# A change to a kernel

A Trainium2 kernel in Tile. Each change is traced through the code before it is run; then its result is given, and at the end why.

## The inputs

From the reference program:

~~~python
D_MODEL = 1024
BATCH = 1
SEQ = 256
DEPTH = 1
CHUNK = 64
N_HEADS_A = 4
HEAD_DIM_A = 64
WIDTH_A = N_HEADS_A * 2 * HEAD_DIM_A
Q_BLOCK = 128
N_HEADS_B = 8
HEAD_DIM_B = 64
WIDTH_B = N_HEADS_B * HEAD_DIM_B
N_PREV_CHUNKS = 8
REL_CLIP = 128
IN_COLS = 3 * WIDTH_A + 3 * WIDTH_B + 2 * D_MODEL
N_EXPERTS = 32
TOP_K = 4
D_FF = 1024
SWIGLU_ALPHA = 1.702
SWIGLU_LIMIT = 7.0
EXPERT_BLOCK = 128
DEEPNORM_ALPHA = (2 * DEPTH) ** 0.25
DEEPNORM_BETA = (8 * DEPTH) ** -0.25
LN_EPS = 1e-5
kernel_name = "hybrid_diffattn_chunkband_moe_deepnorm"
_drawn_inputs = setup_inputs
def setup_inputs(seed: int = 0) -> dict:
    key = jax.random.key(seed)
    ks = jax.random.split(key, 24)
    L, D, E, F = DEPTH, D_MODEL, N_EXPERTS, D_FF
    nrm = lambda k, shape: jax.random.normal(k, shape, jnp.float32)
    col_scale = np.ones((IN_COLS,), np.float32)
    col_scale[2 * WIDTH_A:3 * WIDTH_A] = DEEPNORM_BETA
    col_scale[3 * WIDTH_A + 2 * WIDTH_B:3 * WIDTH_A + 3 * WIDTH_B] = DEEPNORM_BETA
    return {
        "x": nrm(ks[0], (BATCH, SEQ, D)),
        "ln_in_g": 1.0 + 0.05 * nrm(ks[1], (D,)),
        "ln_in_b": 0.02 * nrm(ks[2], (D,)),
        "w_in": nrm(ks[3], (L, D, IN_COLS)) * (D ** -0.5) * jnp.asarray(col_scale),
        "b_gate": 0.02 * nrm(ks[4], (L, 2 * D)),
        "lambda_q1": 0.1 * nrm(ks[5], (L, HEAD_DIM_A)),
        "lambda_k1": 0.1 * nrm(ks[6], (L, HEAD_DIM_A)),
        "lambda_q2": 0.1 * nrm(ks[7], (L, HEAD_DIM_A)),
        "lambda_k2": 0.1 * nrm(ks[8], (L, HEAD_DIM_A)),
        "subln_w": 1.0 + 0.05 * nrm(ks[9], (L, 2 * HEAD_DIM_A)),
        "rel_bias": 0.1 * nrm(ks[10], (L, N_HEADS_B, 2 * REL_CLIP + 1)),
        "w_branch_a": nrm(ks[11], (L, WIDTH_A, D)) * (WIDTH_A ** -0.5) * DEEPNORM_BETA,
        "w_branch_b": nrm(ks[12], (L, WIDTH_B, D)) * (WIDTH_B ** -0.5) * DEEPNORM_BETA,
        "w_out": nrm(ks[13], (L, D, D)) * (D ** -0.5) * DEEPNORM_BETA,
        "ln1_g": 1.0 + 0.05 * nrm(ks[14], (L, D)),
        "ln1_b": 0.02 * nrm(ks[15], (L, D)),
        "w_router": nrm(ks[16], (L, D, E)) * (D ** -0.5),
        "b_router": 0.01 * nrm(ks[17], (L, E)),
        "w_exp_in": nrm(ks[18], (L, E, D, 2 * F)) * (D ** -0.5) * DEEPNORM_BETA,
        "b_exp_in": 0.01 * nrm(ks[19], (L, E, 2 * F)),
        "w_exp_out": nrm(ks[20], (L, E, F, D)) * (F ** -0.5) * DEEPNORM_BETA,
        "b_exp_out": 0.01 * nrm(ks[21], (L, E, D)),
        "ln2_g": 1.0 + 0.05 * nrm(ks[22], (L, D)),
        "ln2_b": 0.02 * nrm(ks[23], (L, D)),
    }
def setup_inputs(seed=0):
    import zlib
    import numpy as np
    out = dict(_drawn_inputs(seed))
    spreads = {}
    factors = {'b_gate': 8.0,
     'lambda_q1': 200.0,
     'lambda_k1': 4.376,
     'lambda_q2': 5.276,
     'lambda_k2': 7.898,
     'subln_w': 5.985,
     'rel_bias': 8.0,
     'w_branch_b': 3.266,
     'b_router': 21.388,
     'b_exp_in': 26.34,
     'b_exp_out': 8.0,
     'ln2_b': 2.913}
    for name, (base, spread) in spreads.items():
        noise = np.random.default_rng([zlib.crc32(name.encode()), seed]).standard_normal(out[name].shape)
        drawn = base * np.exp(spread * noise) if base else spread * noise
        out[name] = __import__('jax').numpy.asarray(drawn.astype(out[name].dtype))
    for name, factor in factors.items():
        out[name] = (out[name] * factor).astype(out[name].dtype)
    return out
~~~

## The kernel

This version passes the check below. Parts that the changes do not touch are left out, as marked.

~~~python
import math
from contextlib import ExitStack
import concourse.bass as bass
import concourse.tile as tile
from concourse import mybir
from concourse.masks import make_identity
from concourse._compat import with_exitstack
F32 = mybir.dt.float32
F32R = mybir.dt.float32r
BF16 = mybir.dt.bfloat16
I32 = mybir.dt.int32
AF = mybir.ActivationFunctionType
# ... lines 13 to 15 left out
PSUM = bass.MemoryType.PSUM
DRAM = bass.MemoryType.DRAM
P = 128
D = 1024
S = 256
NT = S // P
KC = D // P
HA = 4
HB = 8
DH = 64
NE = 32
FF = 1024
CAP = 64
HALF_CAP = 32
# ... lines 30 to 33 left out
ALPHA = 2.0 ** 0.25
# ... lines 35 to 46 left out
):
    nc = tc.nc
    V, A, G, T = nc.vector, nc.scalar, nc.gpsimd, nc.tensor
    const = ctx.enter_context(tc.tile_pool(name="const", bufs=1))
# ... lines 51 to 53 left out
    keep = ctx.enter_context(tc.tile_pool(name="keep", bufs=1))
    late = es_late.enter_context(tc.tile_pool(name="late", bufs=1, side="right"))
    heads = es_heads.enter_context(tc.tile_pool(name="heads", bufs=1, side="right"))
    early = es_early.enter_context(tc.tile_pool(name="early", bufs=1, side="right"))
    ps = ctx.enter_context(tc.tile_pool(name="ps", bufs=1, space=PSUM))
    n_bank = dict.fromkeys(("sc", "po", "mm", "tr"), 0)
    def bank(shape, name, tag):
        n_bank[tag] += 1
        return ps.tile(shape, F32, name=name, tag=f"{tag}{n_bank[tag] % 2}")
# ... lines 63 to 65 left out
    def turn_by_turn(shape, name):
        n_turn[0] += 1
        return keep.tile(shape, F32, name=name, tag=f"f{n_turn[0] % 4}")
# ... lines 69 to 83 left out
    def rsqrt_eps(pool, var, shape, name):
        ve = pool.tile(shape, F32, name=f"{name}_ve", tag="rs_ve", bufs=2)
        V.tensor_scalar(ve, var, LN_EPS, None, op0=ALU.add)
        r = pool.tile(shape, F32, name=f"{name}_r", tag="rs_r", bufs=2)
        pows.append(G.tensor_tensor(r, ve, nhalf[:, :shape[1]], op=ALU.pow))
        return r
    def ln_stats(halves, name, done=0):
        st = const.tile([P, 2, 6], F32, name=f"{name}_st", tag="ln_st", bufs=2)
        for j in range(2):
            V.bn_stats(st[:, j, :], halves[j])
        mv = const.tile([P, 2], F32, name=f"{name}_mv", tag="ln_mv", bufs=2)
        V.bn_aggr(mv, st)
        return mv[:, 0:1], rsqrt_eps(const, mv[:, 1:2], [P, 1], name)
    def ln_apply(halves, mu, r, g, b, dst):
        for j in range(2):
            c = slice(j * 512, (j + 1) * 512)
            V.scalar_tensor_tensor(dst[:, c], halves[j], mu, g[j], op0=ALU.subtract, op1=ALU.mult)
        for j in range(2):
            c = slice(j * 512, (j + 1) * 512)
            last = V.scalar_tensor_tensor(dst[:, c], dst[:, c], r, b[j], op0=ALU.mult, op1=ALU.add)
# ... lines 104 to 106 left out
    def split(hi, lo, src):
        A.copy(hi, src)
        return V.tensor_tensor(lo, src, hi, op=ALU.subtract)
# ... lines 110 to 112 left out
    F_TAGS = (keep, ("f0", 1), ("f1", 1))
    def split_w(src, name, tags=W_TAGS, eng=V):
# ... lines 115 to 117 left out
        for k in range(0, n, step):
            part = src[:, k:k + step, :]
            hi, lo = [tags[0].tile(list(part.shape), F32R, name=f"{name}_{k}_{i}", tag=t, bufs=bufs)
                      for i, (t, bufs) in enumerate(tags[1:])]
            A.copy(hi, part)
            (eng[k // step % len(eng)] if isinstance(eng, tuple) else eng).tensor_tensor(lo, part, hi, op=ALU.subtract)
            got += [(hi[:, i, :], lo[:, i, :]) for i in range(step)]
        return got
    def mm3(dst, a, b, first, last):
        T.matmul(dst, a[0], b[0], start=first, stop=False)
        T.matmul(dst, a[0], b[1], start=False, stop=False)
# ... lines 129 to 135 stand in the diff
        pw = ps.tile([P, P], F32, name="warm", tag=tag)
        for _ in range(n):
            T.matmul(pw, ident, ident, start=True, stop=True)
    head = ExitStack()
    head.enter_context(tc.manual_schedule(engines={ET.PE, ET.DVE, ET.Activation, ET.Pool, ET.SP}))
    xt = [turn_by_turn([P, D], f"x{t}") for t in range(NT)]
    gb_in = early.tile([4, 512], F32, name="gb_in", tag="obs")
    nc.sync.dma_start(xt[0], x[0, 0:P, :])
    nc.sync.dma_start(gb_in[0:2, :], ln_in_g.rearrange("(j c) -> j c", j=2))
    nc.sync.dma_start(gb_in[2:4, :], ln_in_b.rearrange("(j c) -> j c", j=2))
# ... lines 146 to 167 stand in the diff
    V.memset(nhalf, -0.5)
    V.memset(ones_row, 1.0)
    A.activation(ones_row, ones_row, AF.Exp, scale=0.0)
    stay_warm(8)
    sel = late.tile([4, 4, P], F32R, name="sel", tag="hT_lo")
    V.tensor_copy(sel, ident[0:4, 0:4, None].to_broadcast([4, 4, P]))
    gbs = [late.tile([4, 512], F32R, name=f"gbs{i}", tag=f"mg{i}") for i in range(2)]
    split(*gbs, gb_in)
    gb = [[bank([P, 512], f"gb_in{i}{j}", ("sc", "po")[i]) for j in range(2)] for i in range(2)]
# ... lines 177 to 180 left out
    stay_warm(8)
    hT = (const.tile([P, KC, S], F32R, name="hT_hi", tag="h1"), late.tile([P, KC, S], F32R, name="hT_lo", tag="hT_lo"))
    stats = [ln_stats(two(xt[0]), "ln0_0")]
    def centre(t, j):
        c = slice(j * 512, (j + 1) * 512)
        V.scalar_tensor_tensor(hr[t][j], xt[t][:, c], stats[t][0], gb[0][j], op0=ALU.subtract, op1=ALU.mult)
    def finish(t, j):
        V.scalar_tensor_tensor(hr[t][j], hr[t][j], stats[t][1], gb[1][j], op0=ALU.mult, op1=ALU.add)
    def turn(t, kk):
        pt = bank([P, 4, P], f"ht{t}_{kk}", "tr")
        for j in range(4):
            T.transpose(pt[:, j, :], hr[t][kk][:, j * P:(j + 1) * P], ident)
        hi, lo_ = [h[:, kk * 4:kk * 4 + 4, t * P:(t + 1) * P] for h in hT]
        A.copy(hi, pt)
        return lambda: V.tensor_tensor(lo_, pt, hi, op=ALU.subtract)
    pm_va = [bank([P, 512], f"pR2_{t}", "mm") for t in range(NT)]
    ws = {}
    def rows_part(t, k2):
        for a, b in ((0, 0), (1, 0), (0, 1)):
            for k in range(k2, k2 + 2):
                T.matmul(pm_va[t], hT[a][:, k, t * P:(t + 1) * P], ws[k2][k % 2][b],
                         start=(k == 0 and a == 0 and b == 0), stop=(k == KC - 1 and b == 1))
# ... lines 203 to 228 left out
    qa = early.tile([P, HA, S], F32, name="qa")
    ka = early.tile([P, HA, S], F32, name="ka")
    def first_split(u):
        w, c = ((w_qa, 0), (w_ka, 1))[u // 4]
        return split_w(w[:, :, u % 4 * P:(u % 4 + 1) * P], f"w{c}_{u % 4}", (A_TAGS, B_TAGS, W_TAGS, W_TAGS)[u % 4])
    def first_mm(u, ws):
        if u % 2 == 0:
            pm_first.append(bank([P, 2, S], f"pT{u // 4}_{u}", "mm"))
        for k in range(KC):
            mm3(pm_first[-1][:, u % 2, :], ws[k], [h[:, k, :] for h in hT], k == 0, k == KC - 1)
# ... lines 239 to 245 left out
    for t in range(NT):
        evac(t, va[:, t, :], pm_va[t])
    for u in range(4):
        fs.append(first_split(u + 2))
        first_mm(u, fs[u])
    bg = const.tile([P, 16], F32, name="bg")
# ... lines 252 to 257 stand in the diff
    V.tensor_copy(ext[:, 0:256], rb[:, 255::-1])
    V.tensor_copy(ext[:, 256:384], rb[:, 0:1].to_broadcast([HB, 128]))
    V.tensor_scalar(sub08, subw, 1.0 - LAM_INIT, None, op0=ALU.mult)
    lp = early.tile([1, 2, DH], F32, name="lp")
    V.tensor_tensor(lp, lamv[:, 0::2, :], lamv[:, 1::2, :], op=ALU.mult)
    ls = early.tile([1, 2], F32, name="ls")
    V.tensor_reduce(ls, lp, axis=AX.X, op=ALU.add)
    le = early.tile([1, 2], F32, name="le")
    A.activation(le, ls, AF.Exp)
    l1 = early.tile([1, 1], F32, name="l1")
    V.tensor_tensor(l1, le[:, 0:1], le[:, 1:2], op=ALU.subtract)
# ... lines 269 to 281 stand in the diff
        pt = bank([1, 2, NE], "rows_ps", "tr")
        for i in range(2):
            for k in range(KC):
                T.matmul(pt[:, i, :], g1p[:, i * KC + k:i * KC + k + 1], wr[:, k, :],
                         start=(k == 0), stop=(k == KC - 1))
        V.tensor_scalar(row[:, 0, :], pt[:, 0, :], -1.0, None, op0=ALU.mult)
        V.tensor_tensor(row[:, 1, :], pt[:, 1, :], br, op=ALU.add)
    def small_3():
        pt = bank([P, 2, NE], "rows_all", "tr")
        T.matmul(pt, ones_row, row, start=True, stop=True)
# ... lines 292 to 294 left out
    ones_f = early.tile([P, P], F32, name="ones_f", tag="osq")
# ... lines 296 to 302 left out
    V.scalar_tensor_tensor(ndist, dist, -1.0, dist, op0=ALU.mult, op1=ALU.min)
    bias_a = early.tile([P, HA, S], F32, name="bias_a")
    for h in range(HA):
        V.tensor_scalar(bias_a[:, h, :], ndist, 2.0 ** (-8.0 * (h + 1) / HA), None, op0=ALU.mult)
    V.memset(bias_a[0:64, :, 192:256], NEG)
    ext_d = dram.tile([HB, 384], F32, name="ext_d")
    bias_b = early.tile([P, HB, S], F32, name="bias_b")
# ... lines 310 to 344 left out
    def take(u):
# ... lines 346 to 353 left out
        else:
            for j in range(2):
                n = (c - 6) * 4 + i - 1 + j
                A.activation(gates(c - 6)[:, i - 1 + j, :], pm_of[c][:, j, :], AF.Identity if c == 9 else AF.Sigmoid,
                             bias=bg[:, n:n + 1])
# ... lines 359 to 373 left out
    class Probabilities:
# ... lines 375 to 379 left out
        def multiply(self, qT, kT, j0, hb, kind):
            t, n = self.t, self.n
            pm = [bank([P, hb, n], f"{self.name}_s{t}_{j0}_{c}", kind) for c in range(2)]
# ... lines 383 to 387 left out
        def less_max(self, j0, hb):
            t, n, pm = self.t, self.n, self.pm.pop(j0)
            if self.pr is None:
                if t == 0:
                    both = turn_by_turn([P, 2, 4, n], f"{self.name}_p{t}")
# ... lines 393 to 406 left out
        def sums(self):
            self.rs = early.tile([P, 2, 4], F32, name=f"{self.name}_rs{self.t}", tag="rsum", bufs=2)
# ... lines 409 to 436 left out
    def values_a(t):
        po = bank([P, HA, P], f"oa{t}", "po")
# ... lines 439 to 456 left out
        pt = bank([P, HA, P], f"oaT_ps{t}", "tr")
# ... lines 458 to 460 left out
        V.tensor_scalar(full, pt, sub08, None, op0=ALU.mult)
# ... lines 462 to 479 left out
    def values_b(t):
        po = bank([P, 4, P], f"ob{t}", "po")
# ... lines 482 to 504 left out
        11: [lambda: pb[1].multiply(qb(), kb(), 0, 2, "po"), lambda: pb[0].exps(0, 4)],
        12: [lambda: finish_a(1), lambda: pb[1].less_max(0, 2), lambda: divide_b(0)],
        13: [lambda: pb[1].multiply(qb(), kb(), 2, 2, "sc"), lambda: pb[1].exps(0, 2)],
# ... lines 508 to 516 left out
    for _ in range(5):
# ... lines 518 to 545 left out
    mid = ctx.enter_context(tc.tile_pool(name="mid", bufs=1))
    ring_b = ctx.enter_context(tc.tile_pool(name="ring_b", bufs=2))
    wo = [load_rows(w_out[0], i * 512, f"wo{i}", ring_a) for i in range(2)]
    g1_b = [mid.tile([P, 512], F32, name=f"g1_{n}", tag=f"t{4 + n}") for n in range(2)]
    b1_b = [mid.tile([P, 512], F32, name=f"b1_{n}", tag=f"t{6 + n}") for n in range(2)]
# ... lines 551 to 554 left out
    mgT = ([late.tile([P, 4, S], F32R, name=f"mgT_hi{i}", tag=f"mg{i}") for i in range(2)],
           [mgT_lo[:, i * 4:i * 4 + 4, :] for i in range(2)])
    for i in range(0, KC, 2):
        for b, (w, oT) in enumerate(((wba, oaT), (wbb, obT))):
            ws = split_w(w[:, :, i * P:(i + 2) * P], f"wb{b}_{i}")
            pm = bank([P, 2, S], f"br{i}_{b}", "mm")
# ... lines 561 to 567 left out
        V.tensor_tensor(full, full, g, op=ALU.add)
# ... lines 569 to 571 left out
    r1 = [keep.tile([P, D], F32, name=f"r1_{t}", tag=f"f{2 + t}") for t in range(NT)]
    pm = [[bank([P, 512], f"mo{t}_{n}", ("po", "sc")[n]) for t in range(NT)] for n in range(2)]
    def w_out_part(n, t, kk, ws):
        first, last = ((0, KC - 1), (4 + 2 * t, 3))[n]
        for k in range(kk, kk + len(ws)):
            mm3(pm[n][t], [m[k // 4][:, k % 4, t * P:(t + 1) * P] for m in mgT], ws[k - kk], k == first, k == last)
    def residual(n, t):
        c = slice(n * 512, (n + 1) * 512)
        V.scalar_tensor_tensor(r1[t][:, c], hr[t][n], ALPHA, pm[n][t], op0=ALU.mult, op1=ALU.add)
    slots = const.tile([P, 2, CAP], F32, name="slots")
    G.iota(slots, pattern=[[0, 2], [1, CAP]], base=1, channel_multiplier=0, allow_small_or_imprecise_dtypes=True)
    sel_be = const.tile([3 * NE, NE], BF16, name="sel_be")
    for i in range(3):
        V.tensor_copy(sel_be[i * NE:(i + 1) * NE, :], ident[i * NE:(i + 1) * NE, i * NE:(i + 1) * NE])
    alpha_id = const.tile([P, P], F32, name="alpha_id", tag="alpha_id")
    V.tensor_scalar(alpha_id, ident, ALPHA, None, op0=ALU.mult)
# ... lines 588 to 592 left out
    key_add = mid.tile([NE, NE], F32, name="key_add")
# ... lines 594 to 596 left out
    own_index = mid.tile([NE, 1], F32, name="own_index")
    G.iota(own_index, pattern=[[0, 1]], base=0, channel_multiplier=1, allow_small_or_imprecise_dtypes=True)
    place = mid.tile([NE, NE], F32, name="place")
# ... lines 600 to 603 left out
    by_place = mid.tile([NE, NE], F32, name="by_place")
    counts = mid.tile([NE, 1], F32, name="counts")
    sel_pl = mid.tile([3 * NE, NE], BF16, name="sel_pl")
    meta = mid.tile([1, NE + 1], I32, name="meta")
    room = mid.tile([1, NE + 1], F32, name="room")
    G.iota(room[:, 0:NE].rearrange("p (a b) -> p a b", b=2), pattern=[[0, NE // 2], [CAP - HALF_CAP, 2]], base=HALF_CAP,
           channel_multiplier=0, allow_small_or_imprecise_dtypes=True)
    G.memset(room[:, 0:1], float(CAP))
    G.memset(room[:, SECOND:SECOND + 1], float(CAP + HALF_CAP))
    G.memset(room[:, NE - 1:NE], float(HALF_CAP))
    cnt_pl = mid.tile([1, NE], I32, name="cnt_pl")
    top = const.tile([P, NT, 8], F32, name="top")
    first = const.tile([P, NT, 8], F32, name="first")
    V.memset(first, 3e38)
# ... lines 618 to 634 stand in the diff
    def choose(t):
        V.max(top[:, t, :], lg[:, t, :])
        V.tensor_copy(first[:, t, 0:4], top[:, t, 0:4])
        rep = const.tile([P, NE], F32, name=f"rep{t}", tag="rep", bufs=2)
        V.match_replace(rep, first[:, t, :], lg[:, t, :], 3e38)
        V.tensor_scalar(mask[:, t, :], rep, 3e38, None, op0=ALU.is_equal)
        V.tensor_scalar(mask_f[:, t, :], rep, 3e38, None, op0=ALU.is_equal)
    def ranks(t):
# ... lines 643 to 645 left out
        V.scalar_tensor_tensor(rank[:, t, :], pr[:, t, :], 1.0, mask_f[:, t, :], op0=ALU.add, op1=ALU.mult)
    def gate_exp(t):
        nmax = const.tile([P, 1], F32, name=f"nmax{t}", tag="nmax", bufs=2)
        V.tensor_scalar(nmax, top[:, t, 0:1], -1.0, None, op0=ALU.mult)
        ex = const.tile([P, NE], F32, name=f"ex{t}", tag="ex", bufs=2)
        A.activation(ex, lg[:, t, :], AF.Exp, bias=nmax)
        return ex
    def gate_values(t, ex):
        V.tensor_tensor(ex, ex, mask_f[:, t, :], op=ALU.mult)
        sm = const.tile([P, 1], F32, name=f"gs{t}", tag="gs", bufs=2)
        V.tensor_reduce(sm, ex, axis=AX.X, op=ALU.add)
        rs = const.tile([P, 1], F32, name=f"gr{t}", tag="gr", bufs=2)
        V.reciprocal(rs, sm)
# ... lines 659 to 689 stand in the diff
    ws1 = {4: split_w(wo_src(1, 4), "wo1_4", F_TAGS)}
    for kk in range(0, KC, 2):
        for k in range(2):
            for t in range(NT):
                w_out_part(0, t, kk + k, ws[kk][k:k + 1])
        if kk < 4:
            ws[kk + 4] = split_w(wo_src(0, kk + 4), f"wo0_{kk + 4}")
        else:
            ws1[kk - 4] = split_w(wo_src(1, kk - 4), f"wo1_{kk - 4}")
        if kk == 0:
            parts = const.tile([P, 2, 2, 512], F32R, name="wo1_6", tag="h1")
            split(parts[:, 0], parts[:, 1], wo_src(1, 6))
# ... lines 702 to 768 stand in the diff
    n_piece = [0]
    def piece(name):
        n_piece[0] += 1
        return wslot(order[(n_piece[0] - 1) % len(order)], name)
    be = keep.tile([3 * NE, 2 * FF], BF16, name="be", tag="f0")
    G.dma_start(be, be_d.rearrange("i (e a) c -> (i e) (a c)", e=NE))
    def width(pos):
        return CAP if pos < N_FIXED or (pos % 2 and pos < NE - 1) else HALF_CAP
    def room_of(pos):
        return width(pos) + (HALF_CAP if pos == SECOND else 0)
    def nth(pos):
        if pos == NE - 1:
            return NE - N_FIXED
        return (pos - 1) // 2 if width(pos) == CAP else 14 + pos // 2
# ... lines 783 to 787 left out
    def of_expert(w, e):
        return w[0, e] if isinstance(e, int) else w[0, bass.ds(e, 1)].rearrange("o r c -> (o r) c")
    def load_in(pos, e, tiles=None):
        w1 = []
        src = of_expert(w_exp_in, e).rearrange("(i p k) f -> i p k f", p=P, k=2)
        for i in range(4):
            w = (tiles[i] if tiles else piece(f"w1_{pos}_{i}")).rearrange("p (k f) -> p k f", k=2)
            nc.sync.dma_start(w, src[i])
            w1.append(w)
        return w1
    def load_out(pos, e, tiles=None):
        w2 = []
        src = of_expert(w_exp_out, e).rearrange("(i q p k) c -> i p q k c", q=2, p=P, k=2)
        for i in range(2):
            w = (tiles[i] if tiles else piece(f"w2_{pos}_{i}")).rearrange("p (q k c) -> p q k c", q=2, k=2)
# ... lines 803 to 811 left out
    def last_norm():
        rest = const.tile([3 * NE, P], F32, name="gb2_rest", tag="alpha_id")
        part = const.tile([3 * NE, P], BF16, name="gb2_part", tag="wrg")
# ... lines 815 to 826 left out
    def arrange(step):
        if step == 0:
            own = mid.tile([NE, 1], F32, name="key")
            V.tensor_tensor(keys[:, 1, :], keys[:, 0, :], ident[0:NE, 0:NE], op=ALU.mult)
            V.tensor_reduce(own, keys[:, 1, :], axis=AX.X, op=ALU.add)
            V.tensor_scalar(keys[:, 1, :], keys[:, 0, :], own, None, op0=ALU.is_gt)
            V.tensor_reduce(own, keys[:, 1, :], axis=AX.X, op=ALU.add)
            V.tensor_scalar(by_place, place, own, None, op0=ALU.is_equal)
        if step == 1:
            po = ps.tile([3 * NE, 3, NE], F32, name="order_ps", tag="tr1")
            T.matmul(po[0:1, 0, :], own_index, by_place, start=True, stop=True)
            V.tensor_copy(meta[:, 0:NE], po[0:1, 0, :])
            for i in range(3):
                T.matmul(po[i * NE:(i + 1) * NE, 1, :], ident[0:NE, 0:NE], by_place, start=True, stop=True)
            V.tensor_copy(sel_pl, po[:, 1, :])
            T.matmul(po[0:1, 2, :], counts, by_place, start=True, stop=True)
            V.tensor_copy(cnt_pl, po[0:1, 2, :])
            V.tensor_tensor(keys[0:1, 2, :], po[0:1, 2, :], room[:, 0:NE], op=ALU.is_gt)
            V.tensor_reduce(room[:, NE:], keys[0:1, 2, :], axis=AX.X, op=ALU.add)
            V.tensor_copy(meta[:, NE:], room[:, NE:])
        if step == 2:
            pt = ps.tile([NE, 2, NT, P], F32, name="tables", tag="tr0")
            for i, table in enumerate((rank, gate)):
                for t in range(NT):
                    T.transpose(pt[:, i, t, :], table[:, t, :], ident)
            A.copy(rankT, pt[:, 0])
            A.copy(gateT, pt[:, 1])
        if step == 3:
            pt = ps.tile([P, 2, NT, NE], F32, name="tables_pl", tag="tr1")
            for i, table in enumerate((rankT, gateT)):
                for t in range(NT):
                    T.matmul(pt[:, i, t, :], table[:, t, :], by_place, start=True, stop=True)
            V.tensor_copy(rank[:, :, N_FIXED:], pt[:, 0, :, N_FIXED:])
            V.tensor_copy(gate[:, :, N_FIXED:], pt[:, 1, :, N_FIXED:])
# ... lines 861 to 872 left out
    def onehots(pos, base, w, rk, tag="t6"):
        oh = mid.tile([P, NT, w], F32, name=f"oh{pos}_{base}", tag=tag)
# ... lines 875 to 882 left out
    def gather_rows(pos, base, w, oh):
        n = D * w // P
        px = ps.tile([P, n], F32, name=f"px{pos}_{base}", tag="tr0")
# ... lines 886 to 890 left out
    def gathered(pos, base, px):
        xr = keep.tile(list(px.shape), F32, name=f"xr{pos}_{base}", tag="t0")
        A.copy(xr, px)
        return xr
    def scatter_matrix(pos, base, og, st):
        pst = ps.tile([P, NT, P], F32, name=f"pst{pos}_{base}", tag="tr0")
        for t in range(NT):
            T.transpose(pst[:, t, :], og[:, t], ident)
        V.tensor_copy(st, pst)
    def gather_T(pos, base, w, xr, xe=None):
        n = P // w
        m = KC // n
        pt = ps.tile([P, m, P], F32, name=f"pxt{pos}_{base}", tag="tr0")
        xv = xr.rearrange("r (i p j) -> r i j p", p=P, j=2)
        for q in range(m):
            T.transpose(pt[:, q, :], xv[:, q // 2, q % 2, :], ident)
        if xe is None:
            xe = keep.tile([P, KC, w], F32, name=f"xe{pos}_{base}", tag="t1")
        A.copy(xe.rearrange("p (n m) s -> p n m s", n=n), pt.rearrange("p m (n s) -> p n m s", n=n))
        return xe
    def spread(i):
        pb = ps.tile([P, 512], F32, name=f"gb2_{i}", tag="tr0")
# ... lines 913 to 915 left out
        A.copy((g2, b2)[i // 2][i % 2], pb)
    def gemm1(pos, base, w, xe, w1, before=None):
        n = P // w
        c = FF // n
        if w == CAP:
            gu = [ps.tile([P, c], F32, name=f"gu{pos}_{base}_{i}", tag=f"mm{i}") for i in range(2)]
        else:
            both = ps.tile([P, 2, c], F32, name=f"gu{pos}_{base}", tag=f"mm{0 if base else pos % 2}")
            gu = [both[:, i, :] for i in range(2)]
        def add(lhsT, rows, first, last):
            if w == CAP:
                for i in range(2):
                    for q in range(n):
                        T.matmul(gu[i][q * w:(q + 1) * w, :], lhsT, rows[:, i, q * c:(q + 1) * c], start=first, stop=last)
            else:
                for q in range(n):
                    T.matmul(both[q * w:(q + 1) * w], lhsT, rows[:, :, q * c:(q + 1) * c], start=first, stop=last)
        def biases(first):
            sel = sel_be if pos < N_FIXED else sel_pl
            add(sel[:, pos:pos + 1].to_broadcast([3 * NE, w]), be.rearrange("p (i f) -> p i f", i=2), first, not first)
        late_biases = pos == 0 and base == 0
        if not late_biases:
            biases(True)
# ... lines 939 to 945 stand in the diff
        return gu
    def act(pos, base, gu, both=None, sg=None):
        c = gu[0].shape[-1]
        if both is None:
            both = keep.tile([P, 2, c], F32, name=f"a{pos}_{base}", tag="f1")
            sg = keep.tile([P, c], F32, name=f"sg{pos}_{base}", tag="t2")
        g, u = both[:, 0, :], both[:, 1, :]
        V.tensor_scalar(g, gu[0], SW_LIMIT, None, op0=ALU.min)
        A.activation(sg, g, AF.Sigmoid, scale=SW_ALPHA)
        V.tensor_scalar(u, gu[1], SW_LIMIT, -SW_LIMIT, op0=ALU.min, op1=ALU.max)
        V.scalar_tensor_tensor(u, u, 1.0, g, op0=ALU.add, op1=ALU.mult)
        V.tensor_tensor(u, u, sg, op=ALU.mult)
        return u
    def act_T(pos, base, w, a, aT=None):
        m = KC * w // P
        pt = ps.tile([P, m, P], F32, name=f"pt{pos}_{base}", tag="tr0" if base else "tr1")
        av = a.rearrange("r (q p j) -> r q j p", p=P, j=2)
        for q in range(m):
            T.transpose(pt[:, q, :], av[:, q // 2, q % 2, :], ident)
        if aT is None:
            aT = keep.tile([P, m, P], F32, name=f"aTe{pos}_{base}", tag="t3")
        A.copy(aT, pt)
        return aT
    def gemm2(pos, base, w, aT, w2):
        py = ps.tile([P, 512], F32, name=f"py{pos}_{base}", tag="tr0" if base else "tr1")
        for i in range(2):
            for m in range(4):
                q, j = (m // 2, m % 2) if w == CAP else (m % 2, m // 2)
                f = 2 * i + q
                lhsT = aT[:, 2 * q + j, i * w:(i + 1) * w] if w == CAP else aT[:, j, f * w:(f + 1) * w]
                for n in range(2):
                    r = n * 64 + (0 if w == CAP else q * w)
                    T.matmul(py[r:r + w, :], lhsT, w2[i][:, q, j, n * 512:(n + 1) * 512],
                             start=(i == 0 and (m == 0 or w < CAP and m < 2)),
                             stop=(i == 1 and (m == 3 or w < CAP and m > 1)))
        return py
# ... lines 982 to 992 stand in the diff
            own = keep.tile([P, D], F32, name=f"own{pos}_{base}", tag="f2")
            self.both = own[:, 0:512].rearrange("p (i c) -> p i c", i=2)
            self.y = own[:, 0:512]
            self.og = own[:, 512:768].rearrange("p (t s) -> p t s", t=NT)
            self.st = own[:, 768:1024].rearrange("p (t s) -> p t s", t=NT)
            more = mid.tile([P, 512], F32, name=f"more{pos}_{base}", tag="t7")
            self.xe = more[:, 0:256].rearrange("p (k s) -> p k s", k=KC)
            self.aT = more[:, 0:256].rearrange("p (j s) -> p j s", j=2)
            self.sg = more[:, 256:512]
        def gather(self):
            rk = shifted(*self.at)
            oh = onehots(*self.at, HALF_CAP, rk)
            gated(self.at[0], HALF_CAP, rk, self.og)
            self.xr = gather_rows(*self.at, HALF_CAP, oh)
        def turn(self):
            gather_T(*self.at, HALF_CAP, self.xr, self.xe)
        def first(self, w1):
            self.a = act(*self.at, gemm1(*self.at, HALF_CAP, self.xe, w1), self.both, self.sg)
        def second(self, w2):
            scatter_matrix(*self.at, self.og, self.st)
            py = gemm2(*self.at, HALF_CAP, act_T(*self.at, HALF_CAP, self.a, self.aT), w2)
            A.copy(self.y, py)
        def add(self):
            scatter(self.st, self.y)
    BRANCHING = [ET.PE, ET.Activation, ET.DVE, ET.SP]
    def beyond():
        again = [piece(f"again{i}") for i in range(4)]
        with tc.If(n_beyond > 0, preferred_fallthrough_block=False):
            for pos in range(NE):
# ... lines 1022 to 1026 left out
                with ExitStack() as nest:
                    for base in bases:
                        nest.enter_context(tc.If(n_e > base, preferred_fallthrough_block=False))
                        e = expert(pos)
                        block = Further(pos, base)
                        block.gather()
                        block.turn()
# ... lines 1034 to 1039 stand in the diff
    rankT = keep.tile([NE, NT, P], F32, name="rankT", tag="t3")
    y_of = keep.tile([P, 2, 512], F32, name="y", tag="f3")
# ... lines 1042 to 1049 stand in the diff
        w1, w2 = load(pos)
        if pos:
            results(y_of[:, (pos - 1) % 2], py)
        if not more:
            beyond()
            g2 = two(keep.tile([P, D], F32, name="g2", tag="f2"))
# ... lines 1056 to 1063 stand in the diff
            if not more and 0 < k < 5:
                spread(k - 1)
        gu = gemm1(pos, 0, w, xe, w1, before)
        a = act(pos, 0, gu)
        if pos == SECOND:
# ... lines 1069 to 1075 stand in the diff
            output_biases()
            last_norm()
        scatter_matrix(pos, 0, og, st_of[:, pos % 2])
        aT = act_T(pos, 0, w, a)
        if more:
            xe = gather_T(pos + 1, 0, width(pos + 1), xr)
        if pos + 1 == SECOND:
            block = Further(SECOND, CAP)
            block.gather()
        py = gemm2(pos, 0, w, aT, w2)
        if pos + 1 == SECOND:
            block.turn()
        if pos == SECOND:
# ... lines 1089 to 1095 stand in the diff
            r = slice(n * 64, n * 64 + 64)
            T.matmul(acc[t][n], st[r, t, :], y[r, :], start=False, stop=True)
    r2 = piece("r2")[:, 0:2 * D].rearrange("p (t n c) -> p t n c", t=NT, n=2)
# ... lines 1099 to 1105 stand in the diff
    def finished(t, n):
        V.scalar_tensor_tensor(r2[:, t, n], r2[:, t, n], m[t][1], b2[n], op0=ALU.mult, op1=ALU.add)
    def store(t, n, eng=nc.sync):
        eng.dma_start(out[0, t * P:(t + 1) * P, n * 512:(n + 1) * 512], r2[:, t, n])
    normal_on_pool(r2[:, 0, 0], acc[0][0], m[0], g2[0], b2[0], "ln2_shift")
    centred(0, 1)
    centred(1, 0)
# ... lines 1113 to 1116 left out
    store(0, 0, A)
# ... lines 1118 to 1122 left out
_INS = ["x", "ln_in_g", "ln_in_b", "w_in", "b_gate", "lambda_q1", "lambda_k1", "lambda_q2", "lambda_k2",
        "subln_w", "rel_bias", "w_branch_a", "w_branch_b", "w_out", "ln1_g", "ln1_b",
        "w_router", "b_router", "w_exp_in", "b_exp_in", "w_exp_out", "b_exp_out", "ln2_g", "ln2_b"]
_OUTS = [((1, 256, 1024), "float32")]
def kernel(**inputs):
# ... lines 1128 to 1138 left out
    for i, (shape, dtype) in enumerate(_OUTS):
# ... lines 1140 to 1146 left out
~~~

## The check

Each version is built for the chip and then run in the instruction-level simulator with its race detector on. The run must end, and the outputs must be finite and agree with the reference within bounds. A version can fail by a data race, a semaphore race, a deadlock, NaN or inf, wrong values, a read of memory that it has not written, or a refusal by the build. The simulator fills memory that was never written with NaN and refuses most reads of bytes that still belong to an earlier tile. Tile gives a tile its slot at its first write; tiles of one tag take their slots in the order in which the code first writes them, while other ready work may be reordered; a deadlock over slots is found when the kernel is built.

## Change 1, to the kernel above

~~~diff
--- before.py
+++ after.py
@@ -129,7 +129,7 @@
         return T.matmul(dst, a[1], b[0], start=False, stop=last)
     ident = const.tile([P, P], F32, name="ident")
     nhalf = const.tile([P, 8], F32, name="nhalf")
-    ones_row = const.tile([1, P], F32, name="ones_row")
+    ones_row = early.tile([1, P], F32, name="ones_row")
     hr = [[keep.tile([P, 512], F32, name=f"hr{t}{j}", tag=f"t{2 * t + j}") for j in range(2)] for t in range(NT)]
     va = early.tile([P, NT, 512], F32, name="va")
     def stay_warm(n, tag="tr1"):
@@ -146,22 +146,22 @@
     nc.sync.dma_start(xt[1], x[0, P:S, :])
     w_va, w_qa = load_w_in(2, parts=2), load_w_in(0)
     rb = early.tile([HB, 2 * REL + 1], F32, name="rb")
-    bg_row = early.tile([16, P], F32, name="bg_row")
     subw = early.tile([P, 1], F32, name="subw")
     lamv = early.tile([1, 4, DH], F32, name="lamv")
     wr = early.tile([P, KC, NE], F32, name="wr")
     br = early.tile([1, NE], F32, name="br")
-    gb1 = early.tile([2 * KC, P], F32, name="gb1")
+    few = early.tile([40, 2 * P], F32, name="few")
+    gb1, bg_row = few[0:KC, :], few[32:40, :]
     be_f = early.tile([P, 512], F32, name="be_f", tag="be_f")
     nc.sync.dma_start(rb, rel_bias[0])
-    nc.sync.dma_start(bg_row, b_gate[0].rearrange("(c p) -> c p", p=P))
+    nc.sync.dma_start(bg_row, b_gate[0].rearrange("(c p) -> c p", p=2 * P))
     nc.sync.dma_start(subw, subln_w.rearrange("o p -> p o"))
     for i, v in enumerate((lambda_q1, lambda_k1, lambda_q2, lambda_k2)):
         nc.sync.dma_start(lamv[:, i, :], v)
     nc.sync.dma_start(wr, w_router[0].rearrange("(k p) e -> p k e", p=P))
     nc.sync.dma_start(br, b_router)
-    nc.sync.dma_start(gb1[0:KC, :], ln1_g[0].rearrange("(k p) -> k p", p=P))
-    nc.sync.dma_start(gb1[KC:, :], ln1_b[0].rearrange("(k p) -> k p", p=P))
+    nc.sync.dma_start(gb1[0:4, :], ln1_g[0].rearrange("(i c) -> i c", i=4))
+    nc.sync.dma_start(gb1[4:8, :], ln1_b[0].rearrange("(i c) -> i c", i=4))
     nc.sync.dma_start(be_f, b_exp_in[0].rearrange("e (a c) -> (e a) c", c=512))
     w_ka = load_w_in(1)
     make_identity(nc, ident)
@@ -252,6 +252,7 @@
     sub08 = const.tile([P, 1], F32, name="sub08")
     nlam = const.tile([P, 1], F32, name="nlam")
     g1p = early.tile([P, 2 * KC], F32, name="g1p")
+    g1e = const.tile([P, 2, KC], F32, name="g1e")
     wrg = const.tile([P, KC, NE], F32, name="wrg", tag="wrg")
     rows = const.tile([P, 2, NE], F32, name="rows")
     ext = early.tile([HB, 384], F32, name="ext")
@@ -269,13 +270,19 @@
     l2 = early.tile([1, 1], F32, name="l2")
     V.tensor_scalar(l2, l1, LAM_INIT, -1.0, op0=ALU.add, op1=ALU.mult)
     def small_1():
-        pt = bank([P, 16 + 2 * KC + 1], "small", "tr")
-        T.transpose(pt[:, 0:16], bg_row, ident[0:16, 0:16])
-        T.transpose(pt[:, 16:16 + 2 * KC], gb1, ident[0:2 * KC, 0:2 * KC])
-        T.matmul(pt[:, 16 + 2 * KC:], ones_row, l2, start=True, stop=True)
-        V.tensor_copy(bg, pt[:, 0:16])
-        V.tensor_copy(g1p, pt[:, 16:16 + 2 * KC])
-        V.tensor_copy(nlam, pt[:, 16 + 2 * KC:])
+        pt = bank([P, 16 + 4 * KC + 1], "small", "tr")
+        for h in range(2):
+            T.transpose(pt[:, h * 8:h * 8 + 8], bg_row[:, h * P:(h + 1) * P], ident[32:40, 32:40])
+        ways = gb1.rearrange("v (h p) -> v h p", h=2), gb1.rearrange("v (p j) -> v j p", j=2)
+        for i in range(4):
+            T.transpose(pt[:, 16 + i * KC:16 + (i + 1) * KC], ways[i // 2][:, i % 2, :], ident[0:KC, 0:KC])
+        T.matmul(pt[:, 16 + 4 * KC:], ones_row, l2, start=True, stop=True)
+        V.tensor_copy(bg.rearrange("p (r h) -> p h r", h=2), pt[:, 0:16].rearrange("p (h r) -> p h r", h=2))
+        for i, to in enumerate((g1p, g1e.rearrange("p v k -> p (v k)"))):
+            at = 16 + i * 2 * KC
+            V.tensor_copy(to.rearrange("p (v i h) -> p h v i", v=2, h=2),
+                          pt[:, at:at + 2 * KC].rearrange("p (h v i) -> p h v i", h=2, v=2))
+        V.tensor_copy(nlam, pt[:, 16 + 4 * KC:])
     row = early.tile([1, 2, NE], F32, name="row")
     def small_2():
         V.tensor_tensor(wrg, wr, g1p[:, 0:KC, None].to_broadcast([P, KC, NE]), op=ALU.mult)
@@ -618,17 +625,26 @@
     pl = bank([P, NT, NE], "pl", "mm")
     pr = bank([P, NT + 1, NE], "pr", "mm")
     pc = pr[:, NT, :]
+    fold = const.tile([P, NE], F32, name="fold")
+    for i in range(4):
+        V.tensor_copy(fold[i * NE:(i + 1) * NE, :], ident[i * NE:(i + 1) * NE, i * NE:(i + 1) * NE])
     def residual_sum(t, q):
         T.matmul(acc[t][q // 2][:, q % 2 * 256:q % 2 * 256 + 256], alpha_id, h1[:, t, q * 256:(q + 1) * 256],
-                 start=(q % 2 == 0), stop=False)
-    def turn_r(t, kk):
-        pt = bank([P, 4, P], f"rt{t}_{kk}", "tr")
+                 start=False, stop=False)
+    def turn_r(t, kk, part=slice(0, 4)):
+        js = range(4)[part]
+        pt = bank([P, len(js), P], f"rt{t}_{kk}_{js[0]}", "tr")
+        for i, j in enumerate(js):
+            T.transpose(pt[:, i, :], r1[t][:, (kk * 4 + j) * P:(kk * 4 + j + 1) * P], ident)
+        A.copy(rT[kk][:, part, t * P:(t + 1) * P], pt)
+    def logits_part(t, kk):
         for j in range(4):
-            T.transpose(pt[:, j, :], r1[t][:, (kk * 4 + j) * P:(kk * 4 + j + 1) * P], ident)
-        A.copy(rT[kk][:, :, t * P:(t + 1) * P], pt)
-    def logits_part(t, kk):
-        for k in range(kk * 4, kk * 4 + 4):
-            T.matmul(pl[:, t, :], rT[kk][:, k % 4, t * P:(t + 1) * P], wrg[:, k, :], start=(k == 0), stop=(k == KC - 1))
+            T.matmul(p4[j * NE:(j + 1) * NE, t, :], wrg[:, kk * 4 + j, :], rT[kk][:, j, t * P:(t + 1) * P],
+                     start=(kk == 0), stop=(kk == 1))
+    def logits_fold(t):
+        l4 = keep.tile([P, P], F32, name=f"l4_{t}", tag="t0")
+        A.copy(l4, p4[:, t, :])
+        T.matmul(pl[:, t, :], l4, fold, start=True, stop=True)
     def logits(t, mu, rs):
         V.scalar_tensor_tensor(lg[:, t, :], rows[:, 0, :], mu, pl[:, t, :], op0=ALU.mult, op1=ALU.add)
         V.scalar_tensor_tensor(lg[:, t, :], lg[:, t, :], rs, rows[:, 1, :], op0=ALU.mult, op1=ALU.add)
@@ -659,31 +675,40 @@
         V.tensor_scalar(gate[:, t, :], ex, rs, None, op0=ALU.mult)
     def onehot(e, t, oh, rk):
         V.tensor_scalar(oh[:, t, :], slots[:, 0, :], rk, None, op0=ALU.is_equal)
-    def gather_part(t, px, oh):
-        for n in range(2):
-            T.matmul(px[n * 64:(n + 1) * 64, :], oh[:, t, :], h1[:, t, n * 512:(n + 1) * 512],
-                     start=(t == 0), stop=(t == NT - 1))
-    def h1_centre(t, j, mu):
-        c = slice(j * 512, (j + 1) * 512)
-        V.scalar_tensor_tensor(h1[:, t, c], r1[t][:, c], mu, g1_b[j], op0=ALU.subtract, op1=ALU.mult)
-    def h1_finish(t, j, rs):
-        c = slice(j * 512, (j + 1) * 512)
-        V.scalar_tensor_tensor(h1[:, t, c], h1[:, t, c], rs, b1_b[j], op0=ALU.mult, op1=ALU.add)
+    def gather_part(t):
+        for k in range(KC):
+            i, j = k // 2, k % 2
+            T.matmul(px[:, k, :], h1[:, t, i * 256 + j:(i + 1) * 256:2], oh[:, t, :],
+                     start=(t == 0 and k == 0), stop=(t == NT - 1))
+    def normal(t, m, js):
+        for j in js:
+            c = slice(j * 512, (j + 1) * 512)
+            A.activation(h1[:, t, c], r1[t][:, c], AF.Identity, bias=m[2], scale=m[1])
+    def shifted_mean(t, m):
+        shift = const.tile([P, 1], F32, name=f"ln1_shift{t}", tag="shift", bufs=2)
+        V.scalar_tensor_tensor(shift, m[0], -1.0, m[1], op0=ALU.mult, op1=ALU.mult)
+        return m + (shift,)
+    def h1_finish():
+        for t in range(NT):
+            for j in range(2):
+                c = slice(j * 512, (j + 1) * 512)
+                V.tensor_tensor(h1[:, t, c], h1[:, t, c], g1_b[j], op=ALU.mult)
+                V.tensor_tensor(h1[:, t, c], h1[:, t, c], b1_b[j], op=ALU.add)
     def wo_src(n, kk):
         return wo[kk // 4][:, kk % 4:kk % 4 + 2, n * 512:(n + 1) * 512]
-    def bn(t, j):
-        V.bn_stats(ln1_st[:, t, j, :], r1[t][:, j * 512:(j + 1) * 512])
+    def bn(t, i, n):
+        V.bn_stats(ln1_st[t][:, i // n, :], r1[t][:, i * 256:(i + n) * 256])
     def aggregate(t, st, name):
         mv = const.tile([P, 2], F32, name=f"{name}_mv{t}", tag="ln_mv", bufs=2)
-        V.bn_aggr(mv, st[:, t])
+        V.bn_aggr(mv, st[t])
         return mv[:, 0:1], rsqrt_eps(const, mv[:, 1:2], [P, 1], f"{name}_{t}")
     def normal_on_pool(dst, src, m, g, b, name):
-        shift = const.tile([P, 1], F32, name=name, tag="shift")
+        shift = const.tile([P, 1], F32, name=name, tag="shift", bufs=2)
         V.scalar_tensor_tensor(shift, m[0], -1.0, m[1], op0=ALU.mult, op1=ALU.mult)
         A.activation(dst, src, AF.Identity, bias=shift, scale=m[1])
         G.tensor_tensor(dst, dst, g, op=ALU.mult)
         G.tensor_tensor(dst, dst, b, op=ALU.add)
-    ln1_st = const.tile([P, NT, 2, 6], F32, name="ln1_st", tag="ln1_st")
+    ln1_st = [const.tile([P, 2 + 2 * t, 6], F32, name=f"ln1_st{t}") for t in range(NT)]
     in_order = ExitStack()
     in_order.enter_context(tc.manual_schedule(engines={ET.PE, ET.DVE, ET.Activation, ET.Pool}))
     ws = {kk: split_w(wo_src(0, kk), f"wo0_{kk}") for kk in (0, 2)}
@@ -702,67 +727,80 @@
             ws1[6] = [(parts[:, 0, i, :], parts[:, 1, i, :]) for i in range(2)]
     for t in range(NT):
         residual(0, t)
-        bn(t, 0)
+    bn(0, 0, 2)
+    bn(1, 0, 1)
+    bn(1, 1, 1)
     for kk in (4, 6, 0, 2):
         w_out_part(1, 0, kk, ws1[kk])
     residual(1, 0)
-    bn(0, 1)
+    bn(0, 2, 2)
     m0 = aggregate(0, ln1_st, "ln1")
-    w_out_part(1, 1, 6, ws1[6])
-    h1 = const.tile([P, NT, D], F32, name="h1", tag="h1")
-    for j in range(2):
-        h1_centre(0, j, m0[0])
-    for j in range(2):
-        h1_finish(0, j, m0[1])
-    w_out_part(1, 1, 4, ws1[4])
+    p4 = bank([P, NT, P], "p4", "po")
+    px = bank([P, KC, CAP], "px0_0", "po")
+    def last_part(q, k):
+        c = slice(q * 256, (q + 1) * 256)
+        a, b = [m[k // 4][:, k % 4, P:2 * P] for m in mgT], ws1[k // 2 * 2][k % 2]
+        mm3(pm[1][1][:, c], a, [v[:, c] for v in b], q == 0 and k == 6, k == 3)
+    def last_residual(q):
+        c = slice(q * 256, (q + 1) * 256)
+        d = slice(512 + q * 256, 512 + (q + 1) * 256)
+        V.scalar_tensor_tensor(r1[1][:, d], hr[1][1][:, c], ALPHA, pm[1][1][:, c], op0=ALU.mult, op1=ALU.add)
+        bn(1, 2 + q, 1)
+    for k in (6, 7, 4, 5, 0, 1, 2, 3):
+        last_part(0, k)
+    m0 = shifted_mean(0, m0)
+    last_residual(0)
     rT = [keep.tile([P, 4, S], F32, name=f"rT{i}", tag=f"f{i}") for i in range(2)]
-    w_out_part(1, 1, 0, ws1[0])
     turn_r(0, 0)
     turn_r(0, 1)
-    w_out_part(1, 1, 2, ws1[2][:1])
-    turn_r(1, 0)
-    w_out_part(1, 1, 3, ws1[2][1:])
+    for k in (6, 7, 4, 5):
+        last_part(1, k)
+    h1 = const.tile([P, NT, D], F32, name="h1", tag="h1")
     logits_part(0, 0)
     logits_part(0, 1)
-    residual(1, 1)
-    turn_r(1, 1)
-    bn(1, 1)
+    turn_r(1, 0)
+    last_part(1, 0)
+    last_part(1, 1)
+    logits_fold(0)
+    last_part(1, 2)
+    turn_r(1, 1, slice(0, 2))
+    last_part(1, 3)
+    normal(0, m0, (0, 1))
+    logits(0, m0[0], m0[1])
+    last_residual(1)
     m1 = aggregate(1, ln1_st, "ln1")
-    logits(0, *m0)
+    logits_part(1, 0)
+    turn_r(1, 1, slice(2, 4))
     choose(0)
-    normal_on_pool(h1[:, 1, 512:], r1[1][:, 512:], m1, g1_b[1], b1_b[1], "ln1_shift")
-    ex0 = gate_exp(0)
-    h1_centre(1, 0, m1[0])
-    logits_part(1, 0)
     logits_part(1, 1)
+    m1 = shifted_mean(1, m1)
     ranks(0)
-    acc = [[bank([P, 512], f"acc{t}{n}", ("po", "sc")[t]) for n in range(2)] for t in range(NT)]
-    residual_sum(0, 0)
-    residual_sum(0, 1)
-    residual_sum(0, 2)
-    logits(1, *m1)
-    oh = mid.tile([P, NT, CAP], F32, name="oh0_0", tag="t4")
+    oh = keep.tile([P, NT, CAP], F32, name="oh0_0", tag="t2")
     onehot(0, 0, oh, rank[:, 0, 0:1])
+    logits_fold(1)
+    gather_part(0)
+    logits(1, m1[0], m1[1])
+    normal(1, m1, (0, 1))
     choose(1)
-    h1_finish(1, 0, m1[1])
-    px = bank([P, 512], "px0_0", "tr")
-    gather_part(0, px, oh)
+    stay_warm(3, "tr0")
     ranks(1)
-    residual_sum(0, 3)
     for t in range(NT):
         T.matmul(pc, ones_b, mask[:, t, :], start=(t == 0), stop=(t == NT - 1))
     onehot(0, 1, oh, rank[:, 1, 0:1])
-    residual_sum(1, 0)
-    gather_part(1, px, oh)
+    gather_part(1)
+    xe0 = [keep.tile([P, 4, CAP], F32, name=f"xe0_{i}", tag=f"t{1 - i}") for i in range(2)]
+    for k in range(4):
+        V.tensor_scalar(xe0[0][:, k, :], px[:, k, :], g1e[:, 0, k:k + 1], g1e[:, 1, k:k + 1], op0=ALU.mult, op1=ALU.add)
+        A.activation(xe0[1][:, k, :], px[:, k + 4, :], AF.Identity, scale=g1e[:, 0, k + 4:k + 5],
+                     bias=g1e[:, 1, k + 4:k + 5])
     keys = const.tile([NE, 4, NE], F32, name="keys", tag="wrg")
     V.scalar_tensor_tensor(keys[:, 0, :], pc[0:NE, :], float(NE), key_add, op0=ALU.mult, op1=ALU.add)
     V.tensor_tensor(keys[:, 1, :], pc[0:NE, :], ident[0:NE, 0:NE], op=ALU.mult)
     V.tensor_reduce(counts, keys[:, 1, :], axis=AX.X, op=ALU.add)
-    ex1 = gate_exp(1)
-    gate_values(0, ex0)
-    gate_values(1, ex1)
-    residual_sum(1, 1)
-    residual_sum(1, 2)
+    ex = [gate_exp(t) for t in range(NT)]
+    for t in range(NT):
+        gate_values(t, ex[t])
+    acc = [[bank([P, 512], f"acc{t}{n}", ("po", "sc")[t]) for n in range(2)] for t in range(NT)]
     es_late.close()
     ring_c = ctx.enter_context(tc.tile_pool(name="ring_c", bufs=2, side="right"))
     order = (ring_b,) * 2 + (ring_a,) * 3 + (ring_d,) + (ring_a,) * 2 + (ring_c,) * 2
@@ -939,7 +977,7 @@
         for k in range(KC):
             if before:
                 before(k)
-            add(xe[:, k, :], w1[k // 2][:, k % 2, :].rearrange("p (i f) -> p i f", i=2), late_biases and k == 0,
+            add(xe[k // 4][:, k % 4, :] if isinstance(xe, list) else xe[:, k, :], w1[k // 2][:, k % 2, :].rearrange("p (i f) -> p i f", i=2), late_biases and k == 0,
                 not late_biases and k == KC - 1)
         if late_biases:
             biases(False)
@@ -982,11 +1020,11 @@
     def results(y, py):
         A.copy(y[:, 0:256], py[:, 0:256])
         V.tensor_copy(y[:, 256:], py[:, 256:])
-    def scatter(st, y):
+    def scatter(st, y, first=False):
         for t in range(NT):
             for n in range(2):
                 r = slice(n * 64, n * 64 + 64)
-                T.matmul(acc[t][n], st[r, t, :], y[r, :], start=False, stop=False)
+                T.matmul(acc[t][n], st[r, t, :], y[r, :], start=first, stop=False)
     class Further:
         def __init__(self, pos, base):
             self.at = pos, base
@@ -1034,6 +1072,8 @@
                         block.first(load_in(pos, e, again))
                         block.second(load_out(pos, e, again))
                         block.add()
+    arrange(0)
+    h1_finish()
     work = mid.tile([P, 512], F32, name="og", tag="t5")
     og = work[:, 0:256].rearrange("p (t s) -> p t s", t=NT)
     gateT = work[0:NE, 256:512].rearrange("p (t s) -> p t s", t=NT)
@@ -1042,8 +1082,7 @@
     st_of = mid.tile([P, 2, NT, P], F32, name="st", tag="t4")
     on_sp = ExitStack()
     on_sp.enter_context(tc.manual_schedule(engines={ET.SP}))
-    xe = gather_T(0, 0, CAP, gathered(0, 0, px))
-    residual_sum(1, 3)
+    xe = xe0
     for pos in range(NE):
         more = pos + 1 < NE
         w = width(pos)
@@ -1056,8 +1095,6 @@
             b2 = [mid.tile([P, 512], F32, name=f"b2_{n}", tag=f"t{6 + n}") for n in range(2)]
         gated(pos, w, shifted(pos, 0), og)
         oh = onehots(pos + 1, 0, width(pos + 1), shifted(pos + 1, 0)) if more else None
-        if pos == 0:
-            arrange(0)
         def before(k):
             if pos == 0 and k in (3, 5, 7):
                 arrange(k // 2)
@@ -1069,7 +1106,11 @@
             block.first(w1)
         xr = gather_rows(pos + 1, 0, width(pos + 1), oh) if more else None
         if pos:
-            scatter(st_of[:, (pos - 1) % 2], y_of[:, (pos - 1) % 2])
+            scatter(st_of[:, (pos - 1) % 2], y_of[:, (pos - 1) % 2], pos == 1)
+        if pos == 8:
+            for t in range(NT):
+                for q in range(4):
+                    residual_sum(t, q)
         if pos == 20:
             n_beyond = nc.values_load(meta[0:1, NE:NE + 1], engines=BRANCHING, min_val=0, max_val=NE)
         if pos == 12:
@@ -1089,7 +1130,7 @@
             block.second(w2)
             block.add()
     y, st = y_of[:, (NE - 1) % 2], st_of[:, (NE - 1) % 2]
-    bs = const.tile([P, NT, 2, 6], F32, name="ln2_st", tag="ln1_st")
+    bs = [const.tile([P, 2, 6], F32, name=f"ln2_st{t}", tag=f"ln1_st{t}") for t in range(NT)]
     results(y, py)
     for t in range(NT):
         for n in range(2):
@@ -1099,7 +1140,7 @@
     m = []
     for t in range(NT):
         for n in range(2):
-            V.bn_stats(bs[:, t, n, :], acc[t][n])
+            V.bn_stats(bs[t][:, n, :], acc[t][n])
         m.append(aggregate(t, bs, "ln2"))
     def centred(t, n):
         V.scalar_tensor_tensor(r2[:, t, n], acc[t][n], m[t][0], g2[n], op0=ALU.subtract, op1=ALU.mult)
~~~

### Trace

1. Hunks in order.
- `ones_row` moves from `const` to `early`.
- `few` [40,256] holds `gb1` (rows 0:8) and `bg_row` (rows 32:40); new DMA layouts.
- `g1e` [P,2,8] is added.
- `small_1`: wider PSUM tile, six transposes, rearranged copies.
- `fold`; `residual_sum` always `start=False`; `turn_r` in parts; logits through `p4` and `logits_fold` (`l4`, tag t0).
- Transposed `gather_part`; `normal`, `shifted_mean`, `h1_finish`; `shift` bufs=2; `ln1_st` per tile.
- Reordered middle: `p4`, `px` on po banks, `last_part`, `oh` on keep t2, `xe0` on keep t1/t0, later `acc`.
- `gemm1` takes a list `xe`; `scatter` takes `first`.
- `arrange(0)` and `h1_finish()` before the loop; `residual_sum` at pos 8; `bs` per tile.

2. `ones_row`. Besides the `A.activation` of `ones_row` on itself, printed readers are `small_1` and `small_3`, which also read `early` tiles `l2` and `row`, so they run inside that pool's life. Other readers would lie in omitted lines.

3. `small_1` layouts. `bg_row[r, h*128+p]` = b_gate[(2r+h)*128+p]. The transpose puts it at `pt[p, h*8+r]`; the copy writes `bg` column 2r+h, the old chunk index. Data and `ident[32:40, 32:40]` both start at partition 32. `gb1` row v*4+i holds 256 elements from i*256. Ways 0: `pt[p,16+h*8+v*4+i]` = vec[i*256+h*128+p] goes to `g1p` column v*8+2i+h, chunk k=2i+h as before. Ways 1: vec[i*256+2p+j] goes to `g1e[p,v,2i+j]`. `gather_part` gives `px[p,k,:]` feature i*256+j+2p for k=2i+j, and `load_in`'s "(i p k) f" puts row i*256+2p+k at `w1[i][p,k]`. All three agree. The tile is 49 fp32, inside one bank, with no accumulation.

4. po bank parity. Let c be the po counter before `pm`. `pm[0][0]`=c+1, `pm[0][1]`=c+2, `p4`=c+3, `px`=c+4, `acc[0][0]`=c+5, `acc[0][1]`=c+6. `p4` and `px` follow `pm[0][*]`, both read by `residual(0,t)` earlier. `acc[0]` is first written at pos 1, after `logits_fold(1)` and the `xe0` reads. `acc[1]` on sc follows `pm[1]`, last read by `last_residual(1)`. No slot cycle forms.

5. `last_part` flags. The Trainium skill, PSUM, states that a start matmul clears the written bits of the whole bank on the quadrants it writes, and later matmuls overwrite where a bit is clear. q=0,k=6 starts; columns 0:256 accumulate k=6,7,4,5,0,1,2,3. On the chip, at q=1,k=6 columns 256:512 have clear bits and overwrite, then 7,4,5,0,1,2,3 add. All eight k appear per half. `pm[1][0]` is the other sc bank and the interleaved `turn_r`, `logits_part` and `logits_fold(0)` use tr, po and mm, so no foreign start lands between.

6. `p4`. Each j writes quadrant j*32, K=128, N=128. Order: (0,0) start, (0,1) add, `logits_fold(0)` copy, (1,0) start, (1,1) add. The t=1 start clears bits only after t=0 is complete. `fold[q*32+e, e]`=1, so `pl[tok,e]` sums the four partial quadrants. `pl` t=1 start leaves t=0 data. Each `fold` copy keeps input and output on the same partitions, 96:128 included.

7. `rT` coverage. `logits_part(1,1)` reads `rT[1][:,0:4,128:256]`, written by `turn_r(1,1,slice(0,2))` (r1 columns 512:768, after `last_residual(0)`) and `slice(2,4)` (768:1024, after `last_residual(1)`). Tags f0/f1 hold `ws1[4]`: with step 2 its lo part sits in f1. `turn_r(0,0)` writes `rT[0]` (f0) on ACT, needing release of `ws1[4]` hi. Who still reads it? `last_part(1,4)` and `last_part(1,5)`, issued on PE after `turn_r(0,0)` and `turn_r(0,1)`. That needs a cycle check.

8. Cycle check under `manual_schedule`. ACT copy of `rT[0]` waits on PE `last_part(1,5)`. PE order: transposes of `turn_r(0,0)` (tr bank a), `turn_r(0,1)` (bank b), then `last_part(1,6..5)`. The first needs bank a free, the second bank b; earlier tr users are finished. `last_part(1,6)` writes `pm[1][1]`, ordered after DVE `last_residual(0)`, which needs only `last_part(0,*)` and `shifted_mean(0)` ahead of it; that waits on the Pool pow, independent of ACT. So PE reaches k=5, ACT proceeds, then `logits_part(0,0)` runs. Closed.

9. Tag h1. `parts` (`ws1[6]`) is last read at `last_part(1,7)`; `h1` is first written by `normal(0)` afterwards. Closed by that order.

10. Tags t0..t3 on keep hold `hr`: t0=`hr[0][0]`, t1=`hr[0][1]`, t2=`hr[1][0]`, t3=`hr[1][1]`. `l4_0` takes t0 after `residual(0,0)`. `oh` takes t2 after `residual(0,1)`. `l4_1` follows `l4_0`. `xe0[0]` takes t1, `xe0[1]` takes t0 after the `logits_fold(1)` matmul. In the loop at pos 0: `sg` (t2) follows `gather_part(1)`; `xr` (t0) and the next `xe` (t1) come after `gemm1` read `xe0`. Every predecessor's last reader precedes in code.

11. Statistics. `ln1_st[0]` [P,2,6]: `bn(0,0,2)` index 0, columns 0:512; `bn(0,2,2)` index 1, 512:1024. `ln1_st[1]` [P,4,6]: indices 0..3 of 256 columns each, all written before `aggregate(1)`. `bs[t]` reuses tag `ln1_st{t}`; the default tag presumably equals the name, and a separate tag would cost 64 bytes. `shift` holds two live tiles, released at `normal(t)`, before `ln2_shift`.

12. `px` accumulation. [P,8,64] fp32 is 2 KiB, one bank. Only t=0,k=0 starts; on the chip k=1..7 overwrite clear bits and t=1 adds. `p4` is the other po bank. `h1` is then normalized without gain; `xe0` applies g and b. Empty slots get b rather than 0, finite, and their gate in `og` is zero. `normal(1)` precedes `gather_part(1)`.

13. Two engines on `px`: DVE reads k 0:4, ACT reads k 4:8 of one bank. The Trainium skill, PSUM, warns that even two readers collide; Tile serializes same-bank pairs of two engines within one tensor, and `px` is one tile. DVE k, ACT k alternate in code order, acyclic.

14. `h1_finish` updates `h1` in place after `gather_part(1)` reads it, and before `gather_rows(1)` and `residual_sum`. It reads `g1_b` (mid t4,t5) and `b1_b` (t6,t7). `work` (t5), `st_of` (t4), `onehots` (t6), `more` (t7) are written later in code. `arrange(0)` touches none; `gateT` is written at `arrange(2)` in the loop. `mid` is not the closed `late` pool.

15. `acc` starts. `scatter` at pos 1 starts each of four banks once, all 128 partitions, 512 columns. Further's `add` runs at pos SECOND, whose value is in omitted lines; if SECOND were 0 it would precede the start, but `pos + 1 == SECOND` builds the block, so SECOND ≥ 1, and `add` follows `scatter` in that trip. `residual_sum` at pos 8 adds. `output_biases` at pos 12 has an omitted body, already a mid-chain add. The n=1 start matmul uses rows 64:128, a different row tile but its own bank.

16. Legality. `A.activation` with pointer scale and bias from SBUF and a PSUM input matches `normal_on_pool`'s form; both DVE pointer scalars are fp32. The stride-2 stationary operand is element-aligned. SBUF growth is small: `fold` 128 B, `g1e` 64 B, `few` replaces two 512 B tiles.

17. Weighing. No certain fault appears. The riskiest access is `rT` taking f0/f1 while `ws1[4]` is read later, closed by `last_part(1,5)` needing nothing from ACT. Remaining possible risks: a deadlock through omitted lines, tight SBUF, or a refusal at partition 96. A pass is forecast.

Verdict before the run: it passes the check (chance of passing: 66 in 100).

### Result

The version failed with a data race.

~~~text
PsumBankConflict: PSUM bank conflict (core 0): PE WRITE(small_503) and the earlier PE WRITE(small_503) both use PSUM bank 0, partitions 0-31, and nothing orders them: the earlier instruction is PE instruction #210 and engine PE is only synchronized with PE instructions through #136. PSUM collision: two Tensor Engine matmuls from different row tiles (stationary operands at SBUF partitions 32 and 0, tiling mode 32x128) write the same PSUM bank quadrant (partitions 0-127 and 0-127) without ordering. The PE array runs different row tiles of one tiling mode concurrently; on trn2 this is NRT error 1004 (PSUM_COLLISION) at 4 or more fp32 columns per matmul and silently wrong sums at 1-2 columns.
Prior Instruction I-505 :  PE Matmult out=[dt.float32@small_503_set+8:[[49, 128], [1, 8]]] in=[dt.float32@ident_78_set+4128:[[128, 8], [1, 8]], dt.float32@few_105_set+8320:[[256, 8], [1, 128]]] start_tensor_calc=True stop_tensor_calc=True is_transpose=True tile_size=(32, 128) tile_position=(32, 0) 
Current Instruction I-506 :  PE Matmult wait:S[DMAHW0_49]>=48 out=[dt.float32@small_503_set+16:[[49, 128], [1, 8]]] in=[dt.float32@ident_78_set:[[128, 8], [1, 8]], dt.float32@few_105_set:[[256, 8], [1, 128]]] start_tensor_calc=True stop_tensor_calc=True is_transpose=True tile_size=(32, 128) tile_position=(0, 0) 
~~~

## Why change 1 failed

Another version passed the same check. Against the failing version (the hunks that bear on the fault; 2 others are left out):

~~~diff
--- before.py
+++ after.py
@@ -150,18 +150,17 @@
     lamv = early.tile([1, 4, DH], F32, name="lamv")
     wr = early.tile([P, KC, NE], F32, name="wr")
     br = early.tile([1, NE], F32, name="br")
-    few = early.tile([40, 2 * P], F32, name="few")
-    gb1, bg_row = few[0:KC, :], few[32:40, :]
+    few = early.tile([16, 2 * P], F32, name="few")
     be_f = early.tile([P, 512], F32, name="be_f", tag="be_f")
     nc.sync.dma_start(rb, rel_bias[0])
-    nc.sync.dma_start(bg_row, b_gate[0].rearrange("(c p) -> c p", p=2 * P))
+    nc.sync.dma_start(few[8:16, :], b_gate[0].rearrange("(c p) -> c p", p=2 * P))
     nc.sync.dma_start(subw, subln_w.rearrange("o p -> p o"))
     for i, v in enumerate((lambda_q1, lambda_k1, lambda_q2, lambda_k2)):
         nc.sync.dma_start(lamv[:, i, :], v)
     nc.sync.dma_start(wr, w_router[0].rearrange("(k p) e -> p k e", p=P))
     nc.sync.dma_start(br, b_router)
-    nc.sync.dma_start(gb1[0:4, :], ln1_g[0].rearrange("(i c) -> i c", i=4))
-    nc.sync.dma_start(gb1[4:8, :], ln1_b[0].rearrange("(i c) -> i c", i=4))
+    nc.sync.dma_start(few[0:4, :], ln1_g[0].rearrange("(i c) -> i c", i=4))
+    nc.sync.dma_start(few[4:8, :], ln1_b[0].rearrange("(i c) -> i c", i=4))
     nc.sync.dma_start(be_f, b_exp_in[0].rearrange("e (a c) -> (e a) c", c=512))
     w_ka = load_w_in(1)
     make_identity(nc, ident)
@@ -272,16 +271,13 @@
     def small_1():
         pt = bank([P, 16 + 4 * KC + 1], "small", "tr")
         for h in range(2):
-            T.transpose(pt[:, h * 8:h * 8 + 8], bg_row[:, h * P:(h + 1) * P], ident[32:40, 32:40])
-        ways = gb1.rearrange("v (h p) -> v h p", h=2), gb1.rearrange("v (p j) -> v j p", j=2)
-        for i in range(4):
-            T.transpose(pt[:, 16 + i * KC:16 + (i + 1) * KC], ways[i // 2][:, i % 2, :], ident[0:KC, 0:KC])
+            T.transpose(pt[:, h * 16:h * 16 + 16], few[:, h * P:(h + 1) * P], ident[0:16, 0:16])
+            T.transpose(pt[:, 32 + h * 8:40 + h * 8], few[0:8, h::2], ident[0:8, 0:8])
         T.matmul(pt[:, 16 + 4 * KC:], ones_row, l2, start=True, stop=True)
-        V.tensor_copy(bg.rearrange("p (r h) -> p h r", h=2), pt[:, 0:16].rearrange("p (h r) -> p h r", h=2))
-        for i, to in enumerate((g1p, g1e.rearrange("p v k -> p (v k)"))):
-            at = 16 + i * 2 * KC
-            V.tensor_copy(to.rearrange("p (v i h) -> p h v i", v=2, h=2),
-                          pt[:, at:at + 2 * KC].rearrange("p (h v i) -> p h v i", h=2, v=2))
+        both = pt[:, 0:32].rearrange("p (h r) -> p h r", h=2)
+        V.tensor_copy(bg.rearrange("p (r h) -> p h r", h=2), both[:, :, 8:16])
+        V.tensor_copy(g1p.rearrange("p (r h) -> p h r", h=2), both[:, :, 0:8])
+        V.tensor_copy(g1e.rearrange("p v (i h) -> p h (v i)", h=2), pt[:, 32:48].rearrange("p (h r) -> p h r", h=2))
         V.tensor_copy(nlam, pt[:, 16 + 4 * KC:])
     row = early.tile([1, 2, NE], F32, name="row")
     def small_2():
~~~

In `small_1` all six transposes write one tile, `pt`, 49 fp32 columns in one PSUM bank. The change put `bg_row` at `few[32:40, :]` with `ident[32:40, 32:40]`, so its two transposes run in row tile (32, 0), while the four `gb1` transposes start at partition 0 and run in row tile (0, 0). I-505 is the h=1 `bg_row` transpose (`few` offset 8320 = 32·256+128, columns 8:16). I-506 is the first `gb1` transpose (columns 16:24). Both write partitions 0-127 of bank 0, and I-506 waits only on a DMA semaphore.

The rule stands in the message and in the Trainium skill, PSUM: TensorE writes from different row tiles of one tiling mode into one bank × quadrant collide unless software orders them; disjoint columns do not help. The kernel before the change was safe because `bg_row` was its own tile at partition 0 with `ident[0:16, 0:16]`, one row tile for all.

The repair loads the gate bias into `few[8:16, :]` and transposes `few[:, h * P:(h + 1) * P]` and `few[0:8, h::2]`, all from partition 0. That is a cure: only one row tile remains. A chip would be harmed too: the skill gives error 1004 from 4 fp32 columns up, and each of these writes 8 (not run on a chip).

The trace in hindsight. Step 3 held both facts and did not join them. It noted "Data and `ident[32:40, 32:40]` both start at partition 32" and closed with "The tile is 49 fp32, inside one bank, with no accumulation." It assumed that TensorE writes to disjoint columns of one bank are safe in queue order, and treated partition 32 only as an operand-matching question. The next printed transpose, `ident[0:KC, 0:KC]` on `gb1 = few[0:KC, :]`, shows a second row tile writing the same `pt` immediately afterwards with no other engine between them. Step 15 applied exactly this test to `scatter` ("a different row tile but its own bank") but it was never turned on `small_1`, where the bank is shared. Step 17's "No certain fault appears" was therefore false, and the build raised none of the refusals it listed. The trace named no second fault.

To carry over. When a change moves a small matmul or transpose operand to start partition 32, 64 or 96, list the start partitions of every TensorE write into the same PSUM tile; writes from different row tiles of one tiling mode into one bank and quadrant need to be brought to one row tile (as in the repair), to separate banks or quadrants, or into explicit order, even on disjoint columns.
